# A change to a kernel

A Trainium2 kernel in raw Bass. Each change is traced through the code before it is run; then its result is given, and at the end why.

## The inputs

From the reference program:

~~~python
D_MODEL = 1024
BATCH = 1
SEQ = 512
DEPTH = 1
GRID_W = 64
CTX_LEN = 256
MIX_WIDTH = D_MODEL
HG_WIDTH = MIX_WIDTH // 2
HG_HEADS = 4
HG_KDIM = 128
HG_KEYS = HG_HEADS * HG_KDIM
HG_VDIM = HG_WIDTH // HG_HEADS
SC_WIDTH = MIX_WIDTH - HG_WIDTH
CONV_W = 3
CHUNK = 32
N_EXPERTS = 16
EC_CAPACITY = 2
EXPERT_DFF = 2 * D_MODEL
N_MOD = 6
EPS = 1e-6
IN_COLS = 3 * HG_KEYS + 2 * HG_WIDTH + 3 * SC_WIDTH
PLE_DIM = 256
NSA_HEADS = 8
NSA_GROUPS = 2
NSA_HPG = NSA_HEADS // NSA_GROUPS
HEAD_DIM = 64
CMP_LEN = 32
CMP_STRIDE = 16
CMP_HIDDEN = 256
SEL_LEN = 64
SEL_TOP = 16
WINDOW = 512
Q_BLOCK = 128
FORCE_SCORE = 1e4
CONV_CH = 512
CONV_WIDTH = 31
D_FF = 2816
FFN_CONV_WIDTH = 3
NEG = -1e30
NSA_Q = NSA_HEADS * HEAD_DIM
NSA_KV = 3 * 2 * NSA_GROUPS * HEAD_DIM
NSA_GATE = 3 * NSA_HEADS
CONV_IN = 2 * CONV_CH
MERGE = 2 * D_MODEL
N_IN = NSA_Q + NSA_KV + NSA_GATE + CONV_IN + MERGE
_drawn_inputs = setup_inputs
def setup_inputs(seed=0):
    out = dict(first_inputs(seed))
    for name, value in second_inputs(seed + 1).items():
        if name != "x":
            out[name + "_2"] = value
    return out
def setup_inputs(seed=0):
    import zlib
    import numpy as np
    out = dict(_drawn_inputs(seed))
    spreads = {}
    factors = {'ctx': 7.592,
     'c_ctx': 8.0,
     'norm_mix': 4.583,
     'norm_ffn': 7.118,
     'hg_norm': 8.0,
     'g_mix_2': 2.791,
     'cmp_pos_k_2': 24.063,
     'cmp_pos_v_2': 22.939,
     'conv_b_2': 4.027,
     'conv_ln_g_2': 2.899,
     'conv_ln_b_2': 8.0,
     'b_conv_out_2': 4.956,
     'ffn_conv_b_2': 4.112,
     'g_ple_2': 27.463}
    for name, (base, spread) in spreads.items():
        noise = np.random.default_rng([zlib.crc32(name.encode()), seed]).standard_normal(out[name].shape)
        drawn = base * np.exp(spread * noise) if base else spread * noise
        out[name] = jnp.asarray(drawn.astype(out[name].dtype))
    for name, factor in factors.items():
        out[name] = (out[name] * factor).astype(out[name].dtype)
    return out
~~~

## The kernel

This version passes the check below. Parts that the changes do not touch are left out, as marked.

~~~python
from contextlib import ExitStack
import concourse.bass as bass
from concourse import mybir
F32 = mybir.dt.float32
F32R = mybir.dt.float32r
I32 = mybir.dt.int32
ALU = mybir.AluOpType
ACT = mybir.ActivationFunctionType
AX = mybir.AxisListType
P = 128
T = 512
D = 1024
SLOT = 4096
EPS = 1e-6
NEG = -1e30
DMA_SEMS = (*(f"g{i}" for i in range(6)), *(f"cg{i}" for i in range(4)), *(f"zf{i}" for i in range(4)), "x0", "x1", "rows0", "rows", "small", "ctx", "wple", *(f"scale{i}" for i in range(4)), *(f"shift{i}" for i in range(4)), "w0", "w1", "ptok", "gf", "out",
            *(f"m{i}" for i in range(9)), "mx", "my", "mg0", "mg1", "mh0", "mh1", "mq0", "mq1")
SEMS = (
    "hi", "lo_v", "pe_gla",
    "pe_pre", "pe_ada", "pe_proj", "pe_scores", "pe_scan", "pe_inter", "pe_fill", "pe_mix", "pe_route", "pe_gather",
    "pe_half", "pe_up", "pe_down", "pe_comb", "pe_sq", "pe_z", "pe_cmp", "pe_att", "pe_val", "pe_mrg", "pe_ffn", "pe_ple", "pe_fin",
    "consts", "stage0", "cp0", "acc", "a_pre", "v_pre", "adatmp", "adaR", "adaT", "uh", "hx", "ul_v",
    "a_proj", "v_proj", "a_gla", "v_gla", "state", "a_fill", "v_fill", "g_y",
    "a_mix", "v_mix", "xt", "sq", "sqs", "wsq", "a_route", "v_route", "pe_back", "xt_back", "v_gather", "a_up", "v_up", "hT", "ys",
    "a_fin1", "v_fin1", "v_norm", "u2h", "u2l_v", "a_z", "v_z", "taps", "a_cmp", "v_cmp", "a_att", "v_att", "g_att",
    "turned_a", "turned_v", "oh", "ol", "a_mrg", "v_mrg", "a_ffn", "v_ffn", "gh", "gl_v",
    "a_ple", "v_ple", "a_fin", "v_fin",
)
class Dry:
    def __getattr__(self, name):
        return self
    def __call__(self, *a, **k):
        return self
def build_program(nc, I, out):
    ctx = ExitStack()
    with ctx:
        s = {n: ctx.enter_context(nc.semaphore("s_" + n)) for n in DMA_SEMS + SEMS}
        at, bank_of, count = {}, {}, {}
        def up(ins, name, *key):
            ins.then_inc(s[name], 1)
            count[name] = at[(name, *key)] = at[name] = count.get(name, 0) + 1
        def so_far(name):
            return count.get(name, 0)
        def val(name, *key):
            return at.get((name, *key) if key else name, 1) if counting else at[(name, *key) if key else name]
# ... lines 46 to 98 left out
        small = mem(600)
# ... lines 100 to 136 left out
        earlier = mem(128, M + 7680)
# ... lines 138 to 178 left out
        lb, oml, noml = small[:, 0:8], small[:, 8:16], small[:, 16:24]
        lbm, lb0, lb1 = small[:, 24:32], small[:, 32:40], small[:, 40:48]
        top = small[0:16, 144:208]
        msrc, mT, mperm = small[:, 272:288], small[0:16, 288:416], small[:, 540:556]
        U2H, U2L = v3(memR(4096, M), 8), v3(memR(4096, M + 4096), 8)
        r1, rr = mem(512, M + 12416), mem(512, M + 19584)
        gain12, rtok, brow = small[:, 560:568], small[:, 568:572], small[:, 576:592]
        roott, rootd = small[:, 595:599], v3(resets, 4)
# ... lines 187 to 204 left out
        KC = v3(small[:, 208:272], 2)
        VC = v3(small[:, 400:528], 2)
        st = [small[:, 24 * i:24 * i + 24] for i in range(4)]
        mx, sm = small[:, 96:128], small[:, 144:176]
        rt, nrt = small[:, 572:576], small[:, 536:540]
# ... lines 210 to 215 left out
        V2H, V2L = v3(memR(4096, M + 8192), 8), v3(memR(4096, M + 13440), 8)
# ... lines 217 to 223 left out
        gh = [(memR(512, M + 21504 + 1024 * i), memR(512, M + 22016 + 1024 * i)) for i in range(4)]
        sq4 = sq3
        E = v3(own(4096, M + 28288), 4)
        sum4 = mem(512, M + 20480)
        Y = v3(mem(4096, M + 4096), 4)
        gfin = mem(1024, M + 21504)
# ... lines 230 to 236 stand in the diff
            fill_at[tile] += n
            assert fill_at[tile] <= 128
            (rows1 if tile else rows0).append((stage[r0:r0 + n, tile, :], src))
            col[name] = PT[:, tile, r0:r0 + n]
        R = "(r c) -> r c"
        lrows("c", I["c"][0].rearrange(R, c=P), 8, 0)
# ... lines 243 to 262 left out
        def cols(w, c0, n):
            def parts(slot):
                dst = slot[:, 0:8 * n].rearrange("p (k n) -> p k n", k=8)
                return [(dst, w[:, c0:c0 + n].rearrange("(k p) n -> p k n", p=P))]
# ... lines 267 to 272 left out
        def rows(w, r0, nk):
            def parts(slot):
                dst = slot[:, 0:nk * D].rearrange("p (k n) -> p k n", k=nk)
# ... lines 276 to 306 left out
        ZF, VI, ZB, QC, GC, GATEC, VC_, GATEB, WO = range(9)
# ... lines 308 to 320 left out
        PG = len(chunks)
# ... lines 322 to 372 left out
        def sync(sp):
            def load_chunk(c, pieces=None):
                for i, (dst, src) in enumerate(chunks[c][0](whole(c))):
                    if pieces and i not in pieces:
                        continue
                    sp.dma_start(dst, src).then_inc(s[{ZF: f"zf{i}", CG: f"cg{i}"}.get(c, f"w{pair[c]}")], 16)
# ... lines 379 to 385 left out
            for q in range(4):
                load_chunk(ZF, [q])
                sp.dma_start(early[q][:, SCALE], ada_part(SCALE, q)).then_inc(s[f"scale{q}"], 16)
# ... lines 389 to 397 left out
            ):
                sp.dma_start(dst, src).then_inc(s["small"], 16)
# ... lines 400 to 421 left out
            sp.wait_ge(s["v_gla"], val("v_gla", "gates", 1))
# ... lines 423 to 436 left out
            for n in (0, 1, 2, 15, *range(3, 15), *range(16, NBLK)):
                if n == 1:
                    sp.wait_ge(s["pe_inter"], val("pe_inter", 1, 3))
                    sp.wait_ge(s["a_fill"], val("a_fill"))
                    sp.wait_ge(s["v_fill"], val("v_fill"))
                    sp.wait_ge(s["g_y"], val("g_y"))
                r, src = n % 24, block(n)
                k = (r - 16) // 2
                if n == 15:
# ... lines 446 to 448 left out
                    continue
                if n == 7:
                    sp.dma_start(once_y, src[:, 0:3072]).then_inc(s["my"], 16)
                    sp.dma_start(once_z, src[:, 3072:4096]).then_inc(s["my"], 16)
                    continue
                if n in HALVED:
                    for half, z in enumerate((slice(0, 2048), slice(2048, 4096))):
                        for m in HALVES.get(n, ()):
# ... lines 457 to 459 left out
                    continue
# ... lines 461 to 475 left out
                if n < NBLK - 4:
                    sp.dma_start(moe_slot[i], src).then_inc(s[f"m{i}"], 16)
                    continue
                sp.dma_start(moe_slot[i][:, 0:2048], src[:, 0:2048]).then_inc(s[f"m{i}"], 16)
                if r % 2:
                    for name, c0, c1 in (("mg", 2048, 4096),) if k == 2 else (("mh", 2048, 3072), ("mq", 3072, 4096)):
                        for e_ in range(2):
                            src = I["w_down"][0, 14 + e_][512 * k:512 * k + 512, :].rearrange("(p r) n -> p (r n)", p=P)
                            sp.dma_start(moe_slot[SLOT_OF[n - 1 + e_]][:, c0:c1], src[:, c0:c1]).then_inc(s[f"{name}{e_}"], 16)
            for c in range(N1, NC_):
                if c < N1 + 2:
                    sp.wait_ge(s["pe_down"], val("pe_down", 7, 1 + c - N1))
                elif c != CK1 + 1:
                    sp.wait_ge(s[freed(c - 2)[0]], val(*freed(c - 2)))
                if c == PG + 1:
                    sp.dma_start(gfin, I["g_final_2"].rearrange("(a d) -> a d", a=1).to_broadcast([P, D])).then_inc(s["gf"], 16)
                if c == GA1:
                    sp.wait_ge(s["pe_att"], val("pe_att", "pT", 7, 1, 2))
                load_chunk(c)
            o_v = out[0].rearrange("(t p) d -> p t d", p=P)
            for t in range(4):
                sp.wait_ge(s["a_fin"], val("a_fin", "o", t))
                sp.wait_ge(s["v_fin"], val("v_fin", "o", t))
                sp.dma_start(o_v[:, t, :], E[:, t, :]).then_inc(s["out"], 16)
            sp.wait_ge(s["out"], 64)
        def half_used(n):
            assert n < 24
            return ("pe_half", n // 8, n % 8 // 2)
        def moe_used(n):
            if n == "ple":
                return ("pe_ple", "e", 7)
            p, r = divmod(n // 2, 12)
            return ("pe_down", p, r - 8) if r >= 8 else ("pe_up", p, r // 4, r % 4)
        def freed(c):
            fixed = {ZF: ("pe_proj", "cgate", 0, 1), VI: ("pe_proj", "vctx", 1), ZB: ("pe_proj", "sigb", 3),
# ... lines 511 to 517 left out
                     PG: ("pe_ple", "pg", 3, 0), PG + 1: ("pe_ple", "pg", 3, 1)}
# ... lines 519 to 524 left out
        def tensor(pe):
# ... lines 526 to 530 left out
            def take(key, *reader):
                b = turn["order"][turn["i"] % len(turn["order"])]
                turn["i"] += 1
                after(b)
                free[b], bank_of[key] = reader, b
                return banks[b]
            def claim(b, key, *reader):
                after(b)
                free[b], bank_of[key] = reader, b
                return banks[b]
            def hold(key, *reader):
                o = take(key, *reader)
                i_ = turn["i"] % len(turn["order"])
                turn["order"] = [x_ for x_ in turn["order"][i_:] + turn["order"][:i_] if x_ != bank_of[key]]
                turn["i"] = 0
                return o
            def let_go(key):
                i_ = turn["i"] % len(turn["order"])
                turn["order"] = turn["order"][i_:] + turn["order"][:i_] + [bank_of[key]]
# ... lines 550 to 556 left out
            def three(o, wh, wl, xh, xl, first, last):
                pe.matmul(o, wh, xh, start=first, stop=False)
                pe.matmul(o, wl, xh, start=False, stop=False)
                return pe.matmul(o, wh, xl, start=False, stop=last)
# ... lines 561 to 569 left out
            def tiles(c, nk):
                n = chunks[c][1] // nk
                return (z[:, 0:nk * n].rearrange("p (k n) -> p k n", k=nk) for z in (high_part(c), low_part(c)))
# ... lines 573 to 577 left out
            def project(o, c, j, xh, xl, nk=8, m=128, ks=None):
                wh, wl = tiles(c, nk)
# ... lines 580 to 584 left out
            def project_tokens(o, c, t, xh, xl):
                wh, wl = tiles(c, 8)
                z = slice(128 * t, 128 * t + 128)
                for k in range(8):
                    weights(c, k, 8)
                    ins = three(o[:, 0:512], xh[:, k, z], xl[:, k, z], wh[:, k, :], wl[:, k, :], k == 0, k == 7)
                return ins
# ... lines 592 to 595 left out
            def ada_columns(q, a, *bs):
                key = ("ada", q)
# ... lines 598 to 601 left out
                pe.wait_ge(s[f"scale{q}" if a == SCALE else f"shift{q}"], 16)
# ... lines 603 to 633 left out
            def ctx_gate(c, d):
                wh, wl = tiles(c, 8)
                for h2 in range(2):
                    o = take(("cg", d, h2), "a_proj", "cg", d, h2)
                    pe.wait_ge(s["v_proj"], val("v_proj", "hc"))
# ... lines 639 to 645 left out
            def ctx_turned(d):
                for t in range(2):
                    o = take(("ck", d, t), "v_proj", "ck", d, t)
                    pe.wait_ge(s["v_proj"], val("v_proj", "kc", d))
                    up(turn_blocks(o, [cA[:, h, 128 * t:128 * t + 128] for h in range(4)]), "pe_proj", "ck", d, t)
            def ctx_state(d):
                o = take(("s0", d), "v_proj", "s0", d)
                pe.wait_ge(s["v_proj"], val("v_proj", "ck", d, 1))
                pe.wait_ge(s["a_proj"], val("a_proj", "vctx", 1))
# ... lines 655 to 660 left out
            wh, wl = tiles(ZF, 8)
# ... lines 662 to 711 left out
            def ada_rows():
                pe.wait_ge(s["consts"], val("consts", "ones256"))
                pe.wait_ge(s["acc"], val("acc", 31))
                for b in range(2):
                    o = claim(b, ("adaR", b), "adaR", b)
                    part = acc[:, 2048 * b:2048 * b + 2048].rearrange("p (j g m) -> p g j m", j=4, g=4)
# ... lines 718 to 740 left out
            def gla(d):
                K = gK[d]
                pe.wait_ge(s["v_gla"], val("v_gla", "gates", d))
# ... lines 744 to 755 left out
                for t in range(4):
# ... lines 757 to 761 left out
                    pe.wait_ge(s["v_gla"], val("v_gla", "sc", d, t))
# ... lines 763 to 767 left out
                def scan_products(i):
                    os_ = [(n_, take(("kv", d, n_), "state", d, n_)) for n_ in (i, i + 1) if n_ < 15]
                    if i == 0:
                        pe.wait_ge(s["v_gla"], val("v_gla", "kt", d, 2))
                        pe.wait_ge(s["a_gla"], val("a_gla", "kt", d, 3))
# ... lines 773 to 779 left out
                def from_states(q):
                    pe.wait_ge(s["state"], val("state", d, 4 * q + 2))
                    if q == 0:
                        pe.wait_ge(s["v_proj"], val("v_proj", "s0", d))
# ... lines 784 to 806 left out
            def wout(c, os_, js, ks, first, last_, *ready_key):
                wh, wl = tiles(c, 8)
                for k in ks:
                    weights(c, k, 8)
                    if k >= 4:
                        pe.wait_ge(s["g_y"], val("g_y", k - 4))
# ... lines 813 to 839 left out
            pe.wait_ge(s["small"], 64)
# ... lines 841 to 848 left out
            def route_sums(d0):
                pe.wait_ge(s["v_route"], val("v_route", "wrm"))
                for d in (d0, d0 + 1):
                    g = 64 * (d % 2)
                    pe.wait_ge(s["sq"], val("sq", 1, d, 0))
# ... lines 854 to 918 left out
            def gather(p, k):
                i = p % 2
                o = take(("xs", p, k), "v_gather", "xs", p, k)[:, 0:128]
                pe.wait_ge(s["v_gather"], val("v_gather", "sp", p, *(() if p else ("first",))))
# ... lines 923 to 934 left out
            def combine(p, d):
# ... lines 936 to 938 left out
                else:
                    pe.wait_ge(s["ys"], val("ys", p, 1 if p < 7 else 0 if d else "first"))
# ... lines 941 to 988 left out
            def ple_product(n):
# ... lines 990 to 992 left out
                pe.wait_ge(s["a_ple"], val("a_ple", "pt", 1))
# ... lines 994 to 1070 left out
            def four(c, os_, gen, xh, xl, between=()):
                wh, wl = tiles(c, 8)
# ... lines 1073 to 1088 left out
            wh, wl = tiles(CG, 8)
            cols4 = [slice(128 * j, 128 * j + 128) for j in range(4)]
            for k in range(8):
                pe.wait_ge(s["hi"], val("hi", CG, k // 2 if k else "first"))
# ... lines 1093 to 1095 left out
                pe.wait_ge(s["lo_v"], val("lo_v", CG, k // 2 if k else "first"))
# ... lines 1097 to 1105 left out
            for j in range(4):
                if j == 1:
                    for name, row in (("rr", 0), ("r1", 32)):
                        o = take((name,), "a_fin1", name)
                        pe.wait_ge(s["a_fin1"], val("a_fin1", "root"))
# ... lines 1111 to 1119 left out
            def columns(c, c0, m, i):
                o = take(("ct", i), "a_z", "ct", i)
                wh, wl = tiles(c, 8)
# ... lines 1123 to 1277 left out
            for d in range(8):
                wh, wl = tiles(WO2, 4)
# ... lines 1280 to 1304 left out
            for d in range(8):
                wh, wl = tiles(CO2, 4)
# ... lines 1307 to 1309 left out
                for i in range(4):
                    weights(CO2, i, 4)
                    ins = three(o[:, :], wh[:, i, z], wl[:, i, z], CH[:, i, :], CL[:, i, :], i == 0, i == 3)
                up(ins, "pe_mrg", "yb", d)
            up(four(WO3, [take(("wo", d), "xt", "wo", d) for d in range(4)], 0, U2H, U2L), "pe_mrg", "wo", 3)
            for j in range(4):
                o = take(("wo", 4 + j), "xt", "wo", 4 + j)
                up(project(o[:, :], WO3 + 1, j, U2H, U2L), "pe_mrg", "wo", 4 + j)
            os_ = [take(("fg" if j < 2 else "fv", j % 2), "v_ffn", "sfg" if j < 2 else "sfv", j % 2) for j in range(4)]
            up(four(UP, os_, 3, V2H, V2L, ((square_sum, 3, "a_ffn", "ln"),)), "pe_ffn", "fv", 1)
            for c in range(1, 11):
                for j in range(2):
                    t = 2 * c + j
                    for n, part in enumerate(("fg", "fv")):
                        o = take((part, t), "v_ffn", "s" + part, t)
                        up(project(o[:, :], UP + c, 2 * n + j, V2H, V2L), "pe_ffn", part, t)
            def residual_turned(t, h):
                key, reader = ("ht", t, h), ("v_ple" if h else "a_ple", "ht", t, h)
                o = take(key, *reader) if h else claim(bank_of["dn", t], key, *reader)
                pe.wait_ge(s["xt"], val("xt", "dn", 4 * h + 3))
                up(turn_blocks(o, [XT[:, 4 * h + j, 128 * t:128 * t + 128] for j in range(4)]), "pe_ple", "ht", t, h)
            for h in range(2):
                os_ = [take(("dn", 4 * h + j), "xt", "dn", 4 * h + j) for j in range(4)]
                for i, (k0, nk) in enumerate(KD):
                    c = DN + 3 * h + i
                    wh, wl = tiles(c, nk)
                    for k in range(nk):
# ... lines 1337 to 1341 left out
                        zs = [slice(128 * j, 128 * j + 128) for j in range(4)]
                        ins = three_of_four([o[:, :] for o in os_], ([wh[:, k, z] for z in zs], [wl[:, k, z] for z in zs]),
# ... lines 1344 to 1347 left out
            wh, wl = tiles(PG, 8)
            gates = [take(("pg", t, 0), "a_ple", "pg", t, 0) for t in range(4)]
            for k in range(8):
                weights(PG, k, 8)
                u2_ready(4, k)
                for t in range(4):
                    z = slice(128 * t, 128 * t + 128)
                    ins = three(gates[t][:, :], V2H[:, k, z], V2L[:, k, z], wh[:, k, :], wl[:, k, :], k == 0, k == 7)
                    if k == 7:
                        up(ins, "pe_ple", "pg", t, 0)
                if k == 5:
                    o = take(("st", 4), "a_ple", "ln")
                    pe.wait_ge(s["sqs"], val("sqs", 4, 7))
                    for t in range(4):
                        ins = pe.matmul(o[:, 2 * t:2 * t + 2], sum4[:, 128 * t:128 * t + 128], onesD[:, 0:2], start=True, stop=True)
                    up(ins, "pe_sq", 4, 7, 0)
# ... lines 1364 to 1370 stand in the diff
            def copy(o, i):
                return a.activation(o, i, ACT.Copy)
            def ada_tmp(q):
                a.wait_ge(s["pe_ada"], val("pe_ada", q))
                if q > 1:
                    a.wait_ge(s["pe_ada"], val("pe_ada", "T", q - 2))
                up(copy(adatmp[q % 2], bank("ada", q)[:, :]), "adatmp", q)
            done = {g: [] for g in range(1, 6)}
            def square(g, d, ready_key, which=0, gain=1.0):
                bufs = (sq1, sq2, sq3, sq4)[g - 1]
                k = len(done[g])
                a.wait_ge(s["xt"], val("xt", *ready_key))
# ... lines 1383 to 1385 left out
                up(a.activation(bufs[k % 2], XT[:, d, :], ACT.Square, scale=gain), "sq", g, d, which)
                done[g].append((g, d, which))
            def inverse_root(o, g, name):
                a.wait_ge(s["pe_sq"], val("pe_sq", g, 7, 0))
                up(a.activation(o, bank("st", g)[:, :], ACT.Ln, bias=epst), name, "ln")
                a.wait_ge(s[name], val(name, "ln"))
                up(a.activation(o, o, ACT.Exp, scale=-0.5), name, "rstd")
            a.wait_ge(s["consts"], val("consts", "eps"))
            a.activation(small[:, 592:593], epst, ACT.Sqrt)
            for i in range(4):
                if i % 2 == 0:
                    a.wait_ge(s[f"x{i // 2}"], 16)
                up(a.activation(xn[:, i, :], xtok[:, i, :], ACT.Square, accum_out=ss[:, i:i + 1]), "a_pre", "sqx", i)
            a.wait_ge(s["a_pre"], val("a_pre", "sqx", 3))
            up(a.activation(ss[:, 0:4], ss[:, 0:4], ACT.Sqrt, bias=epst, scale=1.0 / D), "a_pre", "rs")
# ... lines 1401 to 1405 left out
            for t in range(4):
                a.wait_ge(s["pe_pre"], val("pe_pre", "xt", t, 0))
                up(copy(XT[:, 0:4, 128 * t:128 * t + 128], v3(bank("xt", t, 0)[:, :], 4)), "a_pre", "xt", t, 0)
# ... lines 1409 to 1412 left out
            def context_root():
                a.wait_ge(s["ctx"], 16)
                a.wait_ge(s["pe_pre"], val("pe_pre", "xt", 3, 1))
                for i in range(2):
                    if i:
                        a.wait_ge(s["a_pre"], val("a_pre", "sqc", 0))
                    up(a.activation(xn[:, 3, :], ctok[:, i, :], ACT.Square, accum_out=ss[:, 4 + i:5 + i]), "a_pre", "sqc", i)
# ... lines 1420 to 1435 left out
            def ctx_gate(d):
# ... lines 1437 to 1443 left out
                a.wait_ge(s["a_proj"], val("a_proj", "cg", d, 1))
# ... lines 1445 to 1447 left out
                a.wait_ge(s["v_proj"], val("v_proj", "last", d))
# ... lines 1449 to 1451 left out
            def gates(d):
                K = gK[d]
                a.wait_ge(s["v_proj"], val("v_proj", "s0", 1))
                a.wait_ge(s["a_proj"], val("a_proj", "sigb" if d else "sig", 3))
# ... lines 1456 to 1462 left out
                a.wait_ge(s["v_gla"], val("v_gla", "k", d))
                if d:
                    a.wait_ge(s["pe_scores"], val("pe_scores", 0, 3))
                    a.wait_ge(s["state"], val("state", 0, 14))
# ... lines 1467 to 1483 left out
            a.wait_ge(s["v_proj"], val("v_proj", "hcm"))
# ... lines 1485 to 1523 left out
            for j in range(2):
                a.wait_ge(s["v_fill"], val("v_fill", "u", j))
                up(a.activation(ymix[:, j, :], u[:, j, :], ACT.Copy, scale=col["conv_w"][:, 4 + j:5 + j]), "a_fill", "y0", j)
            tokens(1)
            for j in range(2, 4):
                a.wait_ge(s["v_fill"], val("v_fill", "u", j))
                up(a.activation(ymix[:, j, :], u[:, j, :], ACT.Copy, scale=col["conv_w"][:, 4 + j:5 + j]), "a_fill", "y0", j)
            for j in range(4):
                a.wait_ge(s["v_fill"], val("v_fill", "yb", j))
                if j < 3:
                    a.wait_ge(s["v_fill"], val("v_fill", "y2", j + 1))
# ... lines 1535 to 1564 left out
            for t in range(4):
                for half in range(2):
                    a.wait_ge(s["pe_route"], val("pe_route", "h2", t, half))
                    up(a.activation(H2[:, t, 512 * half:512 * half + 512], bank("h2", t, half)[:, :], ACT.Copy,
                                    scale=rtok[:, t:t + 1]), "a_route", "h2", t, half)
            def ple_kept(n):
                t, h = divmod(n, 2)
                a.wait_ge(s["pe_ple"], val("pe_ple", "e", n))
                up(copy(E[:, t, 512 * h:512 * h + 512], bank("e", n)[:, :]), "a_ple", "e", n)
            for p in range(8):
# ... lines 1575 to 1584 left out
                for fc in range(5):
# ... lines 1586 to 1592 left out
                    if p == 4 and 0 < fc < 3:
                        a.wait_ge(s["pe_ple"], val("pe_ple", "pt", fc - 1))
# ... lines 1595 to 1609 left out
            for d in range(8):
                a.wait_ge(s["xt"], val("xt", "moe", 7, d))
# ... lines 1612 to 1722 left out
            for d in range(8):
# ... lines 1724 to 1731 left out
                if d == 4:
# ... lines 1733 to 1737 left out
                    for j in range(4):
                        a.wait_ge(s["v_mrg"], val("v_mrg", "xn", j))
                        up(a.activation(CO[:, j, :], CO[:, j, :], ACT.Silu, scale=col["ln_g"][:, j:j + 1],
                                        bias=col["ln_b"][:, j:j + 1]), "a_mrg", "co", j)
# ... lines 1742 to 1749 left out
            def gained(gen, d, gain, name):
                a.wait_ge(s["xt"], val("xt", name, d))
# ... lines 1752 to 1759 left out
            def centre_tap(part, o, t, n):
                a.wait_ge(s["v_ffn"], val("v_ffn", "s" + part, t))
                if t > 1:
                    a.wait_ge(s["v_ffn"], val("v_ffn", "gf", t - 2))
                up(a.activation(o, scaled_up[part], ACT.Identity, scale=col["fcw2"][:, n:n + 1],
                                bias=col["fcb"][:, n:n + 1]), "a_ffn", part, t)
# ... lines 1766 to 1781 left out
            for n in range(44):
# ... lines 1783 to 1792 left out
                if h and kk in (7, 10, 13, 16):
                    t = kk // 3 - 2
                    a.wait_ge(s["gl_v"], val("gl_v", 30 + 2 * t))
                    a.wait_ge(s["pe_ple"], val("pe_ple", "ht", t, 0))
                    up(copy(Y[:, t, 0:512], bank("ht", t, 0)[:, :]), "a_ple", "ht", t, 0)
            for d in range(4, 8):
                gained(4, d, col["g_ple"], "dn")
            for d in range(4, 8):
                square(4, d, ("dn", d))
            a_divide(a, PG + 1)
            a.wait_ge(s["pe_sq"], val("pe_sq", 4, 7, 0))
            up(a.activation(rtok4, v3(bank("st", 4)[:, 0:8], 4)[:, :, 0], ACT.Ln, bias=epst), "a_ple", "ln")
# ... lines 1805 to 1825 stand in the diff
                up(a.activation(E[:, t, 0:512], E[:, t, 0:512], ACT.Copy, scale=rfin[:, t:t + 1]), "a_fin", "o", t)
            for t in range(4):
# ... lines 1828 to 1842 stand in the diff
            def own_wait(name):
                v.wait_ge(s[name], max(1, so_far(name)))
            up(v.memset(flat(stage), 0.0), "stage0")
            v.memset(eps12[0:32, :], EPS * EPS)
            v.memset(eps12[32:64, :], EPS)
            up(v.memset(flat(CP), 0.0), "cp0")
# ... lines 1849 to 1851 left out
            up(v.reciprocal(ss[:, 0:4], ss[:, 0:4]), "v_pre", "rs")
# ... lines 1853 to 1855 left out
            def add_squares(g, d):
                v.wait_ge(s["sq"], val("sq", g, d, 0))
# ... lines 1858 to 1864 left out
            def ada_bias(q):
                v.wait_ge(s["pe_ada"], val("pe_ada", "T", q))
                v.wait_ge(s["v_pre"], val("v_pre", "pt"))
                z = slice(2 * q, 2 * q + 2)
# ... lines 1869 to 1872 left out
            for t in range(4):
                v.wait_ge(s["pe_pre"], val("pe_pre", "xt", t, 1))
                up(v.tensor_copy(XT[:, 4:8, 128 * t:128 * t + 128], v3(bank("xt", t, 1)[:, :], 4)), "v_pre", "xt", t, 1)
            def modulation(q):
                z = slice(2 * q, 2 * q + 2)
# ... lines 1878 to 1904 left out
            for q in range(4):
                ada_bias(q)
                modulation(q)
                if q == 0:
                    v.wait_ge(s["a_pre"], val("a_pre", "xt", 3, 0))
# ... lines 1910 to 1926 left out
            def ctx_gate(d):
                v.wait_ge(s["a_proj"], val("a_proj", "cln", d, 3))
# ... lines 1929 to 1932 left out
                    up(v.tensor_scalar(cA[:, h, :], cA[:, h, :], n_, o_, ALU.mult, ALU.add), "v_proj", "ck1", d, h)
                own_wait("v_proj")
                up(v.tensor_copy(last, cB[:, :, 0 if d else 255]), "v_proj", "last", d)
                v.wait_ge(s["a_proj"], val("a_proj", "cexp", d, 3))
                up(v.tensor_tensor(cA, cA, cB, ALU.mult), "v_proj", "kc", d)
# ... lines 1938 to 1957 left out
            def gates(d):
                K = gK[d]
                v.wait_ge(s["a_gla"], val("a_gla", "ln", d, 3))
# ... lines 1961 to 1968 left out
                v.wait_ge(s["a_gla"], val("a_gla", "e", d))
                up(v.tensor_tensor(gE, gE, K, ALU.mult), "v_gla", "ek", d)
                v.wait_ge(s["a_gla"], val("a_gla", "d", d))
                v.wait_ge(s["a_proj"], val("a_proj", "q", 3))
                v.tensor_tensor(gD, gD, qT, ALU.mult)
                db = dec.rearrange("p h n -> p (h n)").unsqueeze(2).to_broadcast([P, 64, 32])
                v.wait_ge(s["v_gla"], val("v_gla", "ek", d))
# ... lines 1976 to 1982 left out
            v.wait_ge(s["a_proj"], val("a_proj", "cf", 1, 1))
# ... lines 1984 to 1986 left out
            v.wait_ge(s["a_proj"], val("a_proj", "hch"))
            up(v.tensor_tensor(HCL, CF, HCH.bitcast(F32), ALU.subtract), "v_proj", "hc")
# ... lines 1989 to 2007 left out
            v.wait_ge(s["small"], 64)
            def gate_gain(t):
                v.wait_ge(s["a_proj"], val("a_proj", "gtok", t))
                up(v.tensor_tensor(v3(gtok[:, t, :], 4), v3(gtok[:, t, :], 4), grow, ALU.mult), "v_proj", "gtok", t)
            cw = col["conv_w"]
            def gated(j):
                v.wait_ge(s["pe_fill"], val("pe_fill", "v", j))
                v.wait_ge(s["a_fill"], val("a_fill", "c", j))
                up(v.tensor_tensor(u[:, j, :], bank("cv", "v", j)[:, :], u[:, j, :], ALU.mult), "v_fill", "u", j)
            def convolved(j):
                y, x_ = (z.rearrange("p (r c) -> p r c", c=64) for z in (ymix[:, j, :], u[:, j, :]))
                v.wait_ge(s["v_fill"], val("v_fill", "u", j))
                v.wait_ge(s["a_fill"], val("a_fill", "y0", j))
                up(v.scalar_tensor_tensor(out=y[:, :, 1:64], in0=x_[:, :, 0:63], scalar=cw[:, j:j + 1], in1=y[:, :, 1:64],
                                          op0=ALU.mult, op1=ALU.add), "v_fill", "y1", j)
                v.wait_ge(s["v_fill"], val("v_fill", "y1", j))
                up(v.scalar_tensor_tensor(out=y[:, :, 0:63], in0=x_[:, :, 1:64], scalar=cw[:, 8 + j:9 + j], in1=y[:, :, 0:63],
                                          op0=ALU.mult, op1=ALU.add), "v_fill", "y2", j)
            def gla(d):
# ... lines 2027 to 2038 left out
                own_wait("v_gla")
# ... lines 2040 to 2046 left out
                for i in range(16):
                    n = 15 - i if d else i
                    if i < 15:
                        prev = Sring[:, (i - 1) % 7, :, :] if i else S0[:, d, :, :]
                        if i:
                            v.wait_ge(s["state"], val("state", d, i - 1))
# ... lines 2053 to 2066 left out
                    if d and i in (3, 7, 11, 15):
                        j = i // 4
                        v.wait_ge(s["pe_fill"], val("pe_fill", "b", j))
                        v.wait_ge(s["v_fill"], val("v_fill", "y2", j))
# ... lines 2071 to 2133 left out
            v.wait_ge(s["a_route"], val("a_route", "root"))
# ... lines 2135 to 2230 left out
                    up(v.tensor_tensor(o, bank("up", p, 1, fc).rearrange("a (p k) -> a p k", k=4),
                                       stm[:, fc, :].rearrange("a (p k) -> a p k", k=4), ALU.mult), "v_up", p, fc)
# ... lines 2233 to 2240 left out
            def first_rest(key, z):
                v.wait_ge(s["hi"], val("hi", CG, key))
                up(v.tensor_tensor(low_part(CG)[:, z], whole(CG)[:, z], high_part(CG)[:, z].bitcast(F32), ALU.subtract),
                   "lo_v", CG, key)
            def weighted_squares(d):
                v.wait_ge(s["sq"], val("sq", 2, d, 0))
# ... lines 2247 to 2255 left out
            def projected_rest(d):
                v.wait_ge(s["u2h"], val("u2h", 1, d))
                v.wait_ge(s["xt"], val("xt", "moe", 7, d))
# ... lines 2259 to 2330 left out
            def scaled(o, key, m=P):
                v.wait_ge(s["pe_z"], val("pe_z", *key))
# ... lines 2333 to 2362 left out
            def scored(un, n):
# ... lines 2364 to 2367 left out
                for g in range(2):
                    for t in ([0, 1], [2], [3])[n]:
                        N, c0, j = 128 * (t + 1), 128 * (t == 1), 4 * g + t
# ... lines 2371 to 2545 left out
            def token_scaled(part, t):
                v.wait_ge(s["pe_ffn"], val("pe_ffn", *(("fv", 1) if t < 2 else (part, t))))
                if t:
                    v.wait_ge(s["v_ffn"], val("v_ffn", part, t - 1))
                up(v.tensor_tensor(scaled_up[part], bank(part, t)[:, :], rstd3, ALU.mult), "v_ffn", "s" + part, t)
            def outer_taps(part, o, t, n):
                w0, w1_ = col["fcw01"][:, n:n + 1], col["fcw01"][:, 44 + n:45 + n]
                b = scaled_up[part]
                v.wait_ge(s["a_ffn"], val("a_ffn", part, t))
                up(v.scalar_tensor_tensor(out=o[:, 1:], in0=b[:, 0:T - 1], scalar=w1_, in1=o[:, 1:], op0=ALU.mult, op1=ALU.add),
                   "v_ffn", part, t, 1)
                own_wait("v_ffn")
                up(v.scalar_tensor_tensor(out=o[:, 2:], in0=b[:, 0:T - 2], scalar=w0, in1=o[:, 2:], op0=ALU.mult, op1=ALU.add),
                   "v_ffn", part, t)
# ... lines 2560 to 2578 left out
            for n in range(44):
# ... lines 2580 to 2589 left out
                if kk == 21:
                    v.wait_ge(s["pe_ffn"], val("pe_ffn", "dn", h, 21))
                    for d in range(4 * h, 4 * h + 4):
                        up(v.tensor_tensor(XT[:, d, :], bank("dn", d)[:, :], XT[:, d, :], ALU.add), "xt", "dn", d)
            for d in range(4, 8):
                gained(4, d, col["g_ple"])
# ... lines 2596 to 2623 stand in the diff
            def residual_kept(t):
                v.wait_ge(s["pe_ple"], val("pe_ple", "ht", t, 1))
                up(v.tensor_copy(Y[:, t, 512:1024], bank("ht", t, 1)[:, :]), "v_ple", "ht", t, 1)
            residual_kept(0)
            for t in range(4):
                added(t, 0)
            residual_kept(1)
            for t in range(4):
# ... lines 2632 to 2649 stand in the diff
            def select(o, op, fill, base, pattern, mult, *key):
                g.wait_ge(s["consts"], max(1, so_far("consts")))
                fresh(g.affine_select(out=o, in_=o, compare_op=op, fill=fill, base=base, pattern=pattern,
                                      channel_multiplier=mult), *key)
            fresh(g.memset(ident, 0.0), "id0")
            select(ident, ALU.not_equal, 1.0, 0, [[-1, 128]], 1, "ident")
            fresh(g.memset(epst, EPS), "eps")
# ... lines 2657 to 2659 left out
            fresh(g.memset(onesD, 1.0 / D), "onesD")
# ... lines 2661 to 2684 left out
            for j in range(4):
                g.wait_ge(s["a_fill"], val("a_fill", "yh", j))
                up(g.tensor_tensor(YL[:, j, :], ymix[:, j, :], YH[j].bitcast(F32), ALU.subtract), "g_y", j)
            def weights(un, g_):
                Pb, ri = scored_at(un), st[un % 4][:, 16:24]
                i, br = un // 2, un % 2
                g.wait_ge(s["v_att"], val("v_att", "ri", un, g_))
                if un == 0:
                    g.wait_ge(s["a_z"], val("a_z", "gt"))
                for t in range(4):
                    o = Pb[:, 1280 * g_ + off[t]:1280 * g_ + off[t] + 128 * (t + 1)]
                    j, gi = 4 * g_ + t, 8 * (1 + br) + 4 * g_ + i
                    up(g.tensor_scalar(o, o, ri[:, j:j + 1], GT[:, t, gi:gi + 1], ALU.mult, ALU.mult), "g_att", un, g_, t)
            for un in range(8):
                weights(un, 0)
                weights(un, 1)
        FTS = {2: [mem(512, M + 20096), mem(512, M + 20608)]}
        counting = True
        for program in (tensor, scalar, vector, gpsimd):
            program(Dry())
        count.clear()
        counting = False
        block = ctx.enter_context(nc.Block())
        block.sync(sync)
        block.scalar(scalar)
# ... lines 2710 to 2732 left out
~~~

## The check

Each version is built for the chip and then run in the instruction-level simulator with its race detector on. The run must end, and the outputs must be finite and agree with the reference within bounds. A version can fail by a data race, a semaphore race, a deadlock, NaN or inf, wrong values, a read of memory that it has not written, or a refusal by the build. The simulator fills memory that was never written with NaN and refuses most reads of bytes that still belong to an earlier tile.

## Change 1, to the kernel above

~~~diff
--- before.py
+++ after.py
@@ -230,7 +230,7 @@
         gate = [mem(512, M + 22528 + 512 * i) for i in range(4)]
         spent = [mem(512, M + 24576 + 512 * i) for i in range(2)]
         rtok4, rfin, bfin = small[:, 100:104], small[:, 96:100], small[:, 104:108]
-        ssf = small[:, 108:116].rearrange("p (t h) -> p t h", h=2)
+        ssf, ssf_first = small[:, 108:116].rearrange("p (t h) -> p t h", h=2), small[:, 116:117]
         col, fill_at, rows0, rows1 = {}, [0] * 5, [], []
         def lrows(name, src, n, tile):
             r0 = fill_at[tile]
@@ -1364,7 +1364,15 @@
             for t in range(4):
                 residual_turned(t, 1)
                 o = take(("pg", t, 1), "a_ple", "pg", t, 1)
-                up(project_tokens(o, PG + 1, t, V2H, V2L), "pe_ple", "pg", t, 1)
+                if t < 3:
+                    up(project_tokens(o, PG + 1, t, V2H, V2L), "pe_ple", "pg", t, 1)
+                    continue
+                wh, wl = tiles(PG + 1, 8)
+                for n0 in (0, 256):
+                    y = slice(n0, n0 + 256)
+                    for k in range(8):
+                        ins = three(o[:, y], V2H[:, k, 384:512], V2L[:, k, 384:512], wh[:, k, y], wl[:, k, y], k == 0, k == 7)
+                    up(ins, "pe_ple", "pg", 3, 1, *(() if n0 else ("first",)))
         def scalar(a):
             def bank(*key):
                 return banks[bank_of[key]] if key in bank_of else banks[0]
@@ -1805,21 +1813,22 @@
             a.wait_ge(s["a_ple"], val("a_ple", "ln"))
             up(a.activation(rtok4, rtok4, ACT.Exp, scale=-0.5), "a_ple", "rstd")
             a.wait_ge(s["a_ple"], val("a_ple", "rstd"))
-            def gate_of(t, h):
-                a.wait_ge(s["pe_ple"], val("pe_ple", "pg", t, h))
+            def gate_of(t, h, *part):
+                z = {"first": slice(0, 256), "second": slice(256, 512)}[part[0]] if part else slice(0, 512)
+                a.wait_ge(s["pe_ple"], val("pe_ple", "pg", t, h, *(part if part == ("first",) else ())))
                 if h:
                     a.wait_ge(s["xt"], val("xt", "pg", t, 0))
-                up(a.activation(gate[t], bank("pg", t, h)[:, :], ACT.Sigmoid, scale=rtok4[:, t:t + 1]), "a_ple", "pg", t, h)
-            def squares(t, h):
-                a.wait_ge(s["xt"], val("xt", "pg", t, h))
+                up(a.activation(gate[t][:, z], bank("pg", t, h)[:, z], ACT.Sigmoid, scale=rtok4[:, t:t + 1]),
+                   "a_ple", "pg", t, h, *(part if part == ("first",) else ()))
+            def squares(t, h, *part):
+                c0, c1, o = {(): (512 * h, 512 * h + 512, ssf[:, t, h:h + 1]), ("first",): (512, 768, ssf_first),
+                             ("second",): (768, 1024, ssf[:, t, h:h + 1])}[part]
+                key = ("pg", t, h, *(part if part == ("first",) else ()))
+                a.wait_ge(s["xt"], val("xt", *key))
                 if (t, h) != (0, 0):
                     a.wait_ge(s["a_fin"], so_far("a_fin"))
-                up(a.activation(spent[t % 2], Y[:, t, 512 * h:512 * h + 512], ACT.Square, accum_out=ssf[:, t, h:h + 1]),
-                   "a_fin", "sq", t, h)
-            def root(t):
-                a.wait_ge(s["v_fin"], val("v_fin", "b", t))
-                a.wait_ge(s["a_fin"], val("a_fin", "sq", t, 1))
-                up(a.activation(rfin[:, t:t + 1], ssf[:, t, 1:2], ACT.Sqrt, scale=1.0 / D, bias=bfin[:, t:t + 1]), "a_fin", "root", t)
+                up(a.activation(spent[t % 2][:, 0:c1 - c0], Y[:, t, c0:c1], ACT.Square, scale=1.0 / 32, accum_out=o),
+                   "a_fin", "sq", *key[1:])
             def first_half(t):
                 a.wait_ge(s["v_fin"], val("v_fin", "r", t))
                 a.wait_ge(s["v_fin"], val("v_fin", "g", t, 0))
@@ -1828,15 +1837,14 @@
                 gate_of(t, 0)
             for t in range(4):
                 squares(t, 0)
-            for t in range(4):
+            for t in range(3):
                 gate_of(t, 1)
-                if t == 3:
-                    root(2)
                 squares(t, 1)
-                for t_ in {1: (0, 1), 3: (3,)}.get(t, ()):
-                    root(t_)
-                for t_ in {1: (0, 1), 3: (2, 3)}.get(t, ()):
-                    first_half(t_)
+                first_half(t)
+            for part in ("first", "second"):
+                gate_of(3, 1, part)
+                squares(3, 1, part)
+            first_half(3)
         def vector(v):
             def bank(*key):
                 return banks[bank_of[key]] if key in bank_of else banks[0]
@@ -2596,28 +2604,31 @@
             for d in range(4, 8):
                 add_squares(4, d)
             v_divide(v, PG + 1)
-            def added(t, h):
-                z = slice(512 * h, 512 * h + 512)
-                v.wait_ge(s["a_ple"], val("a_ple", "pg", t, h))
+            def added(t, h, *part):
+                z = {(): slice(512 * h, 512 * h + 512), ("first",): slice(512, 768), ("second",): slice(768, 1024)}[part]
+                key = ("pg", t, h, *(part if part == ("first",) else ()))
+                v.wait_ge(s["a_ple"], val("a_ple", *key))
                 v.wait_ge(s["a_ple"], val("a_ple", "e", 2 * t + h))
-                up(v.tensor_tensor(gate[t], gate[t], E[:, t, z], ALU.mult), "v_ple", "g", t, h)
+                g_ = gate[t][:, z.start - 512 * h:z.stop - 512 * h]
+                up(v.tensor_tensor(g_, g_, E[:, t, z], ALU.mult), "v_ple", "g", *key[1:])
                 if h:
                     v.wait_ge(s["v_ple"], val("v_ple", "ht", t, 1))
                 else:
                     v.wait_ge(s["a_ple"], val("a_ple", "ht", t, 0))
                 own_wait("v_ple")
-                up(v.tensor_tensor(Y[:, t, z], Y[:, t, z], gate[t], ALU.add), "xt", "pg", t, h)
-            def final_gain(t, h):
-                z = slice(512 * h, 512 * h + 512)
+                up(v.tensor_tensor(Y[:, t, z], Y[:, t, z], g_, ALU.add), "xt", *key)
+            def final_gain(t, h, *part):
+                z = {(): slice(512 * h, 512 * h + 512), ("first",): slice(512, 768), ("second",): slice(768, 1024)}[part]
+                key = ("pg", t, h, *(part if part == ("first",) else ()))
                 v.wait_ge(s["gf"], 16)
-                v.wait_ge(s["xt"], val("xt", "pg", t, h))
-                up(v.tensor_tensor(E[:, t, z], Y[:, t, z], gfin[:, z], ALU.mult), "v_fin", "g", t, h)
+                v.wait_ge(s["xt"], val("xt", *key))
+                up(v.tensor_tensor(E[:, t, z], Y[:, t, z], gfin[:, z], ALU.mult), "v_fin", "g", *key[1:])
             def first_sum(t):
                 v.wait_ge(s["a_fin"], val("a_fin", "sq", t, 0))
-                up(v.tensor_scalar(bfin[:, t:t + 1], ssf[:, t, 0:1], 1.0 / D, EPS, ALU.mult, ALU.add), "v_fin", "b", t)
+                up(v.tensor_scalar(bfin[:, t:t + 1], ssf[:, t, 0:1], EPS, None, ALU.add), "v_fin", "b", t)
             def inverse(t):
-                v.wait_ge(s["a_fin"], val("a_fin", "root", t))
-                up(v.reciprocal(rfin[:, t:t + 1], rfin[:, t:t + 1]), "v_fin", "r", t)
+                v.wait_ge(s["a_fin"], val("a_fin", "sq", t, 1))
+                up(v.tensor_scalar(rfin[:, t:t + 1], ssf[:, t, 1:2], bfin[:, t:t + 1], None, ALU.add), "v_fin", "r", t)
             def second_half(t):
                 v.wait_ge(s["v_fin"], val("v_fin", "r", t))
                 up(v.tensor_scalar(E[:, t, 512:1024], E[:, t, 512:1024], rfin[:, t:t + 1], None, ALU.mult), "v_fin", "o", t)
@@ -2632,18 +2643,23 @@
                 final_gain(t, 0)
             for t in range(4):
                 first_sum(t)
-            for t in range(4):
+            for t in range(3):
                 if t > 1:
                     residual_kept(t)
                 added(t, 1)
-                if t == 3:
-                    inverse(2)
                 final_gain(t, 1)
-                for t_ in {1: (0, 1), 3: (3,)}.get(t, ()):
-                    if t == 3:
-                        second_half(2)
-                    inverse(t_)
-                    second_half(t_)
+                inverse(t)
+                second_half(t)
+            residual_kept(3)
+            added(3, 1, "first")
+            final_gain(3, 1, "first")
+            v.wait_ge(s["a_fin"], val("a_fin", "sq", 3, 1, "first"))
+            up(v.tensor_tensor(bfin[:, 3:4], bfin[:, 3:4], ssf_first, ALU.add), "v_fin", "b", 3, "first")
+            added(3, 1, "second")
+            final_gain(3, 1, "second")
+            v.wait_ge(s["v_fin"], val("v_fin", "b", 3, "first"))
+            inverse(3)
+            second_half(3)
         def gpsimd(g):
             def fresh(ins, *key):
                 up(ins, "consts", *key)
~~~

### Trace

1. Hunks in order.
- Names: adds `ssf_first = small[:, 116:117]` beside `ssf` (columns 108 to 115).
- Tensor: for t = 3, the `("pg", 3, 1)` product becomes two column halves of one PSUM bank, with a new count `pe_ple ("pg", 3, 1, "first")`.
- Scalar: `gate_of` and `squares` accept a part; Square gets `scale=1.0 / 32`; `root` disappears.
- Scalar loop: t = 0 to 2, then two parts of tile 3, with `first_half` after each tile.
- Vector: `added` and `final_gain` accept a part; `first_sum` and `inverse` have new arithmetic.
- Vector loop: t = 0 to 2, then the two parts of tile 3, with an extra add into `bfin[:, 3:4]`.

2. Names. Is column 116 free? `rfin` is 96 to 99, `rtok4` 100 to 103, `bfin` 104 to 107 and `ssf` 108 to 115, so 116 overlaps none of them. `mx = small[:, 96:128]` overlaps, but so do all the neighbours used in this phase, and attention is long past. The first write is the `accum_out=o` of `squares(3, 1, "first")`. The read is the vector add behind `v.wait_ge(s["a_fin"], val("a_fin", "sq", 3, 1, "first"))`. That wait closes it.

3. Tensor operands. `tiles(PG + 1, 8)` gives 512 columns per k, and `wh[:, k, y]` takes 0:256 and then 256:512. `V2H[:, k, 384:512]` is token tile 3, the slice `project_tokens` would take at t = 3. The output is 128 x 256 fp32, or 1 KiB of a 2 KiB bank. The `weights(c, k, 8)` calls are gone for t = 3, but t = 0, 1 and 2 made them earlier on the same queue for every k. The last increment still has key `("pg", 3, 1)`, so `freed(PG + 1)` resolves as before.

4. Accumulation bits. Does the second half's `k == 0` start destroy the first half? The Trainium skill's PSUM page says the first matmul of a group clears bits over the whole bank but leaves data alone. The first half has then had all 24 of its matmuls (3 x 8), so no later add needs those bits. Values in columns 0:256 survive.

5. Bank sharing. Can ScalarE read 0:256 while TensorE writes 256:512? ScalarE's wait is `val("pe_ple", "pg", 3, 1, "first")`, and TensorE then issues 24 more matmuls into the same `o` with no wait. Nothing orders the two. The same PSUM page says two engines in the same bank and quadrant collide even at disjoint columns, and that reads can return wrong data. The bytes are disjoint, so this is a bank conflict rather than a byte overlap. It stays open as a possible fault, dependent on the two instructions coinciding in time.

6. Tile 3 through `gate`. `gate_of(3, 1, "first")` writes `gate[3][:, 0:256]` after `xt ("pg", 3, 0)`, which is incremented by the add that reads the old gate. `added(3, 1, "first")` then waits for `a_ple ("pg", 3, 1, "first")`, and its slice is `z.start - 512` = 0 to 256. The second part uses 256 to 512 and the plain key. Y and E use 512:768 and 768:1024. Each half is written once and read after its own wait.

7. Square scratch. `spent[t % 2][:, 0:c1 - c0]` is 256 wide for the parts. `a.wait_ge(s["a_fin"], so_far("a_fin"))` waits for all earlier `a_fin` increments, so reuse of `spent[1]` by the parts is ordered.

8. Vector reads of `bfin`. `root` waited on `v_fin "b"`; that wait left with it. Is `inverse(0)` ordered after `first_sum(0)`? Both are on VectorE. Between them `added(0, 1)` and `final_gain(0, 1)` run, and `final_gain` waits on `val("xt", "pg", 0, 1)`, a completion of a later VectorE instruction. The engine is strict FIFO and the skill's vector page says one intervening op already removes the stale read. For tile 3 the extra add is followed by an explicit wait on `("b", 3, "first")`. Closed.

9. Deadlock. Trip t = 0: ScalarE does the gate and square, then `first_half(0)` waits for `r 0`. VectorE does `added(0, 1)`, `final_gain(0, 1)`, then `inverse(0)` waits for `sq 0 1`, already issued ahead of `first_half(0)`. Trip t = 2 is alike, with `residual_kept(2)` ahead of `added`, needing only `pe_ple ht`. Last: the first square feeds the add into `bfin[3]`, the second square feeds `inverse(3)`, then `first_half(3)`. No cycle; `o` for each t is still incremented on both engines.

10. Arithmetic of the statistic. Square with scale 1/32 yields y squared over 1024, so each accumulator is a share of the mean, replacing the old `1.0 / D`. `first_sum` gives `bfin = ssf[:, t, 0] + EPS`. For tile 3, `bfin` also takes `ssf_first`. `inverse` computes `ssf[:, t, 1] + bfin`. The total is mean + EPS for every tile: correct so far.

11. Where is the root taken? The old path was `ACT.Sqrt` into `rfin`, then `v.reciprocal(rfin...)`. Both are deleted. The new line is `v.tensor_scalar(rfin[:, t:t + 1], ssf[:, t, 1:2], bfin[:, t:t + 1], None, ALU.add)`, one addition with no second operation. Does a consumer apply a power? `first_half` uses `ACT.Copy, scale=rfin[:, t:t + 1]`, which multiplies. `second_half` uses `rfin[:, t:t + 1], None, ALU.mult`, which multiplies too. No printed line between them takes a root or reciprocal.

12. Effect. With m = mean + EPS, the output is y * gfin * m instead of y * gfin / sqrt(m), an error factor of m to the power 1.5. This is harmless only if m is near 1 for each token. Y is the residual stream plus the gated `E` term, with no normalisation after it, so nothing pins m to 1. At m = 4 the output is 8 times too large; at m = 0.25 it is one eighth. All 512 tokens are affected. The numbers stay finite, since m is a finite mean.

13. Legality. `tensor_scalar` with a [P, 1] pointer scalar, `tensor_tensor` on [P, 1] SBUF columns, and an ACTIVATE with immediate scale and accumulator are all ordinary forms. All these operands except the gate's PSUM input are SBUF at 4-byte steps.

14. Weighing. The missing inverse root is certain on every schedule and spoils every output row. The shared bank in step 5 is a real hazard and would be met earlier if the overlap is reported, but it depends on timing and touches disjoint bytes. The counts, key names and in-place updates hold. The forecast is a run that ends with finite values far from the reference, with a bank conflict as the main alternative.

Verdict before the run: it gives wrong values (chance of passing: 3 in 100).

### Result

The version failed with a data race.

~~~text
PsumBankConflict: PSUM bank conflict (core 0): Activation READ(bank3) and the earlier PE WRITE(bank3) both use PSUM bank 3, partitions 0-31, and nothing orders them: the earlier instruction is PE instruction #7380 and engine Activation is only synchronized with PE instructions through #7357.
Prior Instruction I-14891 :  PE Matmult out=[dt.float32@bank3_set+256:[[512, 128], [1, 256]]] in=[dt.float32r@r_12288_4096_set+3840:[[4096, 128], [1, 256]], dt.float32r@r_38272_4096_set+3968:[[4096, 128], [1, 128]]] start_tensor_calc=False stop_tensor_calc=False tile_size=(128, 128) tile_position=(0, 0) 
Current Instruction I-2239 : ACT Activation wait:S[s_xt]>=92 out=[dt.float32@high_set+24064:[[28288, 128], [1, 256]]] in=[dt.float32@bank3_set:[[512, 128], [1, 256]], 0, dt.float32@low_set+24295:[[24832, 128], [1, 1]], 0] func=ActivationFunctionType.Sigmoid  update:S[s_a_ple]++1
~~~

## Trying a fix

Step 5 found this. PE #7380 is the 23rd of the second half's 24 products in bank3, +256; Activation's Sigmoid reads columns 0:256, ordered only through #7357, the first half's last. The second half needs its own bank. Steps 11 and 12's lost root is restored too.

~~~diff
--- before.py
+++ after.py
@@ -1371,4 +1371,6 @@
                 for n0 in (0, 256):
                     y = slice(n0, n0 + 256)
+                    if n0:
+                        o = take(("pg", 3, 1, "second"), "a_ple", "pg", 3, 1)
                     for k in range(8):
                         ins = three(o[:, y], V2H[:, k, 384:512], V2L[:, k, 384:512], wh[:, k, y], wl[:, k, y], k == 0, k == 7)
@@ -1819,5 +1821,6 @@
                 if h:
                     a.wait_ge(s["xt"], val("xt", "pg", t, 0))
-                up(a.activation(gate[t][:, z], bank("pg", t, h)[:, z], ACT.Sigmoid, scale=rtok4[:, t:t + 1]),
+                b = bank("pg", t, h, *(part if part == ("second",) else ()))
+                up(a.activation(gate[t][:, z], b[:, z], ACT.Sigmoid, scale=rtok4[:, t:t + 1]),
                    "a_ple", "pg", t, h, *(part if part == ("first",) else ()))
             def squares(t, h, *part):
@@ -1830,4 +1833,8 @@
                 up(a.activation(spent[t % 2][:, 0:c1 - c0], Y[:, t, c0:c1], ACT.Square, scale=1.0 / 32, accum_out=o),
                    "a_fin", "sq", *key[1:])
+            def root(t):
+                a.wait_ge(s["v_fin"], val("v_fin", "b", t, *(("first",) if t == 3 else ())))
+                a.wait_ge(s["a_fin"], val("a_fin", "sq", t, 1))
+                up(a.activation(rfin[:, t:t + 1], ssf[:, t, 1:2], ACT.Sqrt, bias=bfin[:, t:t + 1]), "a_fin", "root", t)
             def first_half(t):
                 a.wait_ge(s["v_fin"], val("v_fin", "r", t))
@@ -1841,8 +1848,10 @@
                 gate_of(t, 1)
                 squares(t, 1)
+                root(t)
                 first_half(t)
             for part in ("first", "second"):
                 gate_of(3, 1, part)
                 squares(3, 1, part)
+            root(3)
             first_half(3)
         def vector(v):
@@ -2628,6 +2637,6 @@
                 up(v.tensor_scalar(bfin[:, t:t + 1], ssf[:, t, 0:1], EPS, None, ALU.add), "v_fin", "b", t)
             def inverse(t):
-                v.wait_ge(s["a_fin"], val("a_fin", "sq", t, 1))
-                up(v.tensor_scalar(rfin[:, t:t + 1], ssf[:, t, 1:2], bfin[:, t:t + 1], None, ALU.add), "v_fin", "r", t)
+                v.wait_ge(s["a_fin"], val("a_fin", "root", t))
+                up(v.reciprocal(rfin[:, t:t + 1], rfin[:, t:t + 1]), "v_fin", "r", t)
             def second_half(t):
                 v.wait_ge(s["v_fin"], val("v_fin", "r", t))
~~~

The extra `take` gives the second half another bank after that bank's reader, so the Sigmoid of the first half no longer shares one with TensorE. That reader likely belongs to an earlier tile, so no cycle is expected. `root` waits for `bfin`, for tile 3 with the first part added, and `reciprocal` restores 1/sqrt(mean + EPS). The remaining risks are the left-out `after` and bank order, and a fault the conflict hid. Chance of passing: 88 in 100.

The patched version passed the check.

The run confirms the separate bank with its wait, but the version was not run on a chip. The patch cures the conflict and keeps the halves. It gives up part of the change: `ACT.Sqrt`, `reciprocal` and the exchange between the two engines return. That repair follows from steps 10 to 12; no run tested either repair alone, so the pass does not show that the root was needed. The forecast's "likely belongs to an earlier tile" rests on left-out lines, and so does the wait of the new `take`, which is made in `after`. "The second half needs its own bank" is stricter than the rule: a wait between the Sigmoid's read and the second half's matmuls would also have ordered them, but TensorE and ScalarE could then not work on the two halves at the same time.

## Why change 1 failed

The rule that decides the case is in the Trainium skill's PSUM page: two engines may not use one bank and quadrant at once, even at disjoint columns. The checker asks for an order between them, not for a coincidence in time. Before the change, `project_tokens` filled the bank and incremented once, at its end, so the reader's wait covered every write. A chip would be harmed whenever the two accesses coincide: the page reports `PSUM_COLLISION` and wrong data for colliding reads.

The trace in hindsight. Step 5 found the exact pair, but left it as "a possible fault, dependent on the two instructions coinciding in time". Step 14 allowed that it "would be met earlier if the overlap is reported", yet ranked the missing root first. Whether the detector needs an actual overlap was not checked. It needs only an absent order, and step 5 had established that: 24 matmuls "with no wait". Such a fault stops the run before any output is compared, so it is met first.

Steps 10 to 12 name a second fault: `inverse` only adds, and the square root and reciprocal are gone. That reading of the code holds. Its effect was never run alone: the failing run stopped earlier, and the patched version mends both. The factors in step 12 (8 and one eighth) are right arithmetic on assumed means. Step 6's "written once" is wrong: the Sigmoid writes each half of `gate[3]` and the multiply in `added` writes it again in place, but that second write is behind a wait, so no fault follows.

To carry over. When a matmul output is split so that a reader may start on the first part, check that the later part goes to another PSUM bank, or that a wait orders its writes against the read: disjoint columns of one bank and quadrant do not separate the engines, and the checker asks for an order, whatever the timing. A conflict without an order also ends the run before a wrong value can be compared.
